# A change to a kernel

A Trainium2 kernel in Tile. Each change is traced through the code before it is run; then its result is given, and at the end why.

## The inputs

From the reference program:

~~~python
D_MODEL = 2048
BATCH = 1
SEQ = 256
DEPTH = 2
N_EVEN = (DEPTH + 1) // 2
N_ODD = DEPTH // 2
EPS = 1e-6
D_FF = 4 * D_MODEL
GROUP_DIM = 128
D_A = D_MODEL // 2
D_B = D_MODEL - D_A
N_A_GROUPS = D_A // GROUP_DIM
CHUNK = 128
CONV_WIDTH = 31
D_AB_IN = 2 * D_A + 2 * D_B
N_HEADS = 16
Q_RANK = 512
KV_RANK = 512
NOPE_DIM = 128
ROPE_DIM = 64
V_DIM = 128
QK_DIM = NOPE_DIM + ROPE_DIM
D_MLA_IN = Q_RANK + KV_RANK + ROPE_DIM
ROPE_THETA = 10000.0
Q_BLOCK = 128
ATTN_SCALE = QK_DIM ** -0.5
kernel_name = "hybrid_sgu_conv_mla_adaln_trunk"
_drawn_inputs = setup_inputs
def setup_inputs(seed: int = 0) -> dict:
    key = jax.random.key(seed)
    ks = jax.random.split(key, 32)
    f = jnp.float32
    nrm = lambda k, shp, sc: jax.random.normal(k, shp, f) * sc
    d = D_MODEL
    return {
        "x": nrm(ks[0], (BATCH, SEQ, d), 1.0),
        "c": nrm(ks[1], (BATCH, d), 1.0),
        "norm1_g": 1.0 + nrm(ks[2], (DEPTH, d), 0.02),
        "norm2_g": 1.0 + nrm(ks[3], (DEPTH, d), 0.02),
        "ada_w": nrm(ks[4], (DEPTH, d, 6 * d), 0.5 * d ** -0.5),
        "ada_b": nrm(ks[5], (DEPTH, 6 * d), 0.01),
        "mlp_w1": nrm(ks[6], (DEPTH, d, D_FF), d ** -0.5),
        "mlp_w2": nrm(ks[7], (DEPTH, D_FF, d), D_FF ** -0.5),
        "ab_w_in": nrm(ks[8], (N_EVEN, d, D_AB_IN), d ** -0.5),
        "sgu_norm_g": 1.0 + nrm(ks[9], (N_EVEN, N_A_GROUPS, GROUP_DIM), 0.02),
        "sgu_w": nrm(ks[10], (N_EVEN, N_A_GROUPS, CHUNK, CHUNK), CHUNK ** -0.5),
        "sgu_b": 1.0 + nrm(ks[11], (N_EVEN, N_A_GROUPS, CHUNK), 0.02),
        "conv_w": nrm(ks[12], (N_EVEN, CONV_WIDTH, D_B), CONV_WIDTH ** -0.5),
        "conv_b": nrm(ks[13], (N_EVEN, D_B), 0.01),
        "conv_ln_g": 1.0 + nrm(ks[14], (N_EVEN, D_B), 0.02),
        "conv_ln_b": nrm(ks[15], (N_EVEN, D_B), 0.01),
        "ab_w_out": nrm(ks[16], (N_EVEN, D_A + D_B, d), (D_A + D_B) ** -0.5),
        "mla_w_in": nrm(ks[17], (N_ODD, d, D_MLA_IN), d ** -0.5),
        "mla_q_norm_g": 1.0 + nrm(ks[18], (N_ODD, Q_RANK), 0.02),
        "mla_kv_norm_g": 1.0 + nrm(ks[19], (N_ODD, KV_RANK), 0.02),
        "mla_w_uq": nrm(ks[20], (N_ODD, Q_RANK, N_HEADS * QK_DIM), Q_RANK ** -0.5),
        "mla_w_ukv": nrm(ks[21], (N_ODD, KV_RANK, N_HEADS * (NOPE_DIM + V_DIM)), KV_RANK ** -0.5),
        "mla_q_head_g": 1.0 + nrm(ks[22], (N_ODD, QK_DIM), 0.02),
        "mla_k_head_g": 1.0 + nrm(ks[23], (N_ODD, QK_DIM), 0.02),
        "mla_w_out": nrm(ks[24], (N_ODD, N_HEADS * V_DIM, d), (N_HEADS * V_DIM) ** -0.5),
    }
def setup_inputs(seed=0):
    import zlib
    import numpy as np
    out = dict(_drawn_inputs(seed))
    spreads = {}
    factors = {'norm1_g': 8.0,
     'norm2_g': 4.595,
     'sgu_norm_g': 24.179,
     'sgu_b': 8.0,
     'conv_b': 64.0,
     'conv_ln_g': 64.0,
     'conv_ln_b': 64.0,
     'mla_q_norm_g': 30.126,
     'mla_kv_norm_g': 34.966,
     'mla_q_head_g': 31.25,
     'mla_k_head_g': 27.158}
    for name, (base, spread) in spreads.items():
        noise = np.random.default_rng([zlib.crc32(name.encode()), seed]).standard_normal(out[name].shape)
        drawn = base * np.exp(spread * noise) if base else spread * noise
        out[name] = __import__('jax').numpy.asarray(drawn.astype(out[name].dtype))
    for name, factor in factors.items():
        out[name] = (out[name] * factor).astype(out[name].dtype)
    return out
~~~

## The kernel

This version passes the check below. Parts that the changes do not touch are left out, as marked.

~~~python
from contextlib import ExitStack
import numpy as np
import concourse.bass as bass
import concourse.tile as tile
from concourse import mybir
from concourse.masks import make_identity
F32 = mybir.dt.float32
F32R = mybir.dt.float32r
I32 = mybir.dt.int32
AF = mybir.ActivationFunctionType
ALU = mybir.AluOpType
AX = mybir.AxisListType
P = 128
D = 2048
T = 256
NH = T // P
KB = D // P
DFF = 8192
EPS = 1e-6
DA = 1024
CONV_W = 31
PAD = CONV_W - 1
HEADS = 16
NOPE = 128
ROPE = 64
QK = NOPE + ROPE
VD = 128
QR = 512
KVR = 512
# ... lines 30 to 37 stand in the diff
    def __init__(self, ctx, tc, t):
        self.tc, self.nc, self.t = tc, tc.nc, t
        pool = lambda n, b, **k: ctx.enter_context(tc.tile_pool(name=n, bufs=b, **k))
        self.const = pool("const", 1)
        self.raw = pool("raw", 4)
        self.wh = pool("wh", 3)
        self.wl = pool("wl", 2)
        self.act = pool("act", 4)
        self.tmp = pool("tmp", 6)
        self.ext = pool("ext", 1)
# ... lines 48 to 62 stand in the diff
        nc.vector.tensor_scalar(out.bitcast(I32), v.bitcast(I32), -0.5, float(0x5F3759DF), op0=ALU.mult, op1=ALU.add)
        pool, tag = (self.small, "nr") if n <= 16 else (self.tmp, "t512")
        a = pool.tile([P, 2, n], F32, tag=tag, name="nr")
        w, b = a[:, 0, :], a[:, 1, :]
        def square_times(f):
            if n == 1:
                nc.vector.scalar_tensor_tensor(w, out, f, out, op0=ALU.mult, op1=ALU.mult)
# ... lines 70 to 74 left out
        nc.vector.scalar_tensor_tensor(w, w, -10 / 3, w, op0=ALU.add, op1=ALU.mult)
        nc.vector.scalar_tensor_tensor(out, w, 5.0, out, op0=ALU.add, op1=ALU.mult)
        square_times(b)
        nc.vector.scalar_tensor_tensor(out, w, 1.5 * 3 / 8, out, op0=ALU.add, op1=ALU.mult)
    def split(self, src, hi, lo, engine=None):
        self.nc.scalar.copy(hi, src)
        (engine or self.nc.vector).tensor_tensor(lo, src, hi.bitcast(F32), op=ALU.subtract)
    def act_pair(self, nkb, name):
        hi = self.act.tile([P, nkb, T], F32R, tag="act", name=name + "_h")
        lo = self.act.tile([P, nkb, T], F32R, tag="act", name=name + "_l")
        return hi, lo
    def transpose4(self, srcs):
        ps = self.tr.tile([P, 512], F32, tag="tr", name="trp")
        for i, s in enumerate(srcs):
            w = s.shape[-1]
            self.nc.tensor.transpose(ps[:w, i * P : i * P + s.shape[0]], s, self.ident[: s.shape[0], : s.shape[0]])
        return ps
    def wraw(self, w, k0, nk, n0, nw, whole=False):
        pool, tag = (self.wh, "wh") if whole else (self.raw, "raw")
        raw = pool.tile([P, 4, 512], F32, tag=tag, name="raw")
        if nw > 512:
            raw = raw.rearrange("p a n -> p (a n)")
            self.nc.sync.dma_start(raw[:, :nw], w[k0 * P : (k0 + 1) * P, n0 : n0 + nw])
        else:
            self.nc.sync.dma_start(
                raw[:, :nk, :nw],
                w[k0 * P : (k0 + nk) * P, n0 : n0 + nw].rearrange("(a p) n -> p a n", p=P),
            )
        return raw
    def wtile(self, w, k0, nk, n0, nw):
        raw = self.wraw(w, k0, nk, n0, nw)
        hi = self.wh.tile([P, 4, 512], F32R, tag="wh", name="wh")
        lo = self.wl.tile([P, 4, 512], F32R, tag="wl", name="wl")
        engine = self.nc.gpsimd if self.first else None
        self.split(raw[:, :nk, :nw], hi[:, :nk, :nw], lo[:, :nk, :nw], engine)
        self.first = max(0, self.first - 1)
        self.side_work(nk * nw / 2048)
        return hi, lo
    def side_work(self, size=1.0):
        if self.hold:
            return
        if self.ada_queue:
            self.ada_credit += self.ada_queue[0][0] * size
# ... lines 118 to 134 stand in the diff
        ps = self.psum2()
        for g in range(0, nkb - 8 if skew else nkb, 4):
            self.gemm_part(ps, x, xk0, w, k0, g, nkb, n0, nw)
        if skew:
            self.gemm_part(ps, x, xk0, w, k0, nkb - 8, nkb, n0, nw, 2)
        return ps
    def gemm_part(self, ps, x, xk0, w, k0, g, nkb, n0, nw, tiles=1, between=None):
        nc = self.nc
        xh, xl = x
        ws = [self.wtile(w, k0 + g + 4 * i, min(4, nkb - g - 4 * i), n0, nw) for i in range(tiles)]
        for h in range(NH):
            o = ps[h][:, :nw]
            for k in range(g, min(g + 4 * tiles, nkb)):
                first, last = k == 0, k == nkb - 1
                hi, lo = ws[(k - g) // 4]
                i = (k - g) % 4
                a = xh[:, xk0 + k, h * P : (h + 1) * P]
                b = xl[:, xk0 + k, h * P : (h + 1) * P]
                nc.tensor.matmul(o, a, hi[:, i, :nw], start=first, stop=False)
                nc.tensor.matmul(o, a, lo[:, i, :nw], start=False, stop=False)
                nc.tensor.matmul(o, b, hi[:, i, :nw], start=False, stop=last)
            if between and h == 0:
                between()
    def gemm_quarter(self, units, x, q, paired):
        ws = []
        for u, (ps, w, n0, nw) in enumerate(units):
            if u == paired:
                self.unit_halves(units[:u], ws, x, q)
            ws.append(self.wtile(w, 4 * q, 4, n0, nw))
            if u >= paired:
                self.unit_halves(units[u : u + 1], ws[u:], x, q)
    def unit_halves(self, units, ws, x, q):
        nc = self.nc
        xh, xl = x
        for h in range(NH):
            for (ps, _, _, nw), (hi, lo) in zip(units, ws):
                o = ps[h][:, :nw]
                for i in range(4):
# ... lines 173 to 177 left out
                    nc.tensor.matmul(o, b, hi[:, i, :nw], start=False, stop=k == KB - 1)
    def ada_finish_col(self, out, layer, j, q, acc):
        nc = self.nc
        ps = self.transpose4([acc[:, i * P : (i + 1) * P] for i in range(4)])
        o = out[:, 4 * q : 4 * q + 4]
        nc.vector.tensor_reduce(o, ps.rearrange("p (a b) -> p a b", a=4), axis=AX.X, op=ALU.add)
        b0 = layer * 96 + j * KB + 4 * q
        nc.vector.tensor_tensor(o, o, self.ada_b[:, b0 : b0 + 4], op=ALU.add)
    def ada_col(self, layer, j):
        nc = self.nc
        box = {}
        def step(kb):
            raw = self.wraw(self.t["ada_w"][layer], kb, 1, j * D, D)
            if kb == 0:
                acc = box["acc"] = self.tmp.tile([P, D], F32, tag="acc", name="acc", bufs=1)
                nc.vector.tensor_scalar(acc, raw, self.cT[:, 0:1], None, op0=ALU.mult)
                return
            acc = box["acc"]
            nc.vector.scalar_tensor_tensor(acc, raw, self.cT[:, kb : kb + 1], acc, op0=ALU.mult, op1=ALU.add)
            if kb == KB - 1:
                out = self.const.tile([P, KB], F32, tag=f"mod{layer}{j}", name=f"mod{layer}{j}")
                for q in range(4):
# ... lines 200 to 232 stand in the diff
        def step(q, i, g):
            if (q, i, g) == (0, 0, 0):
                for j in (j0, j0 + 1):
                    self.mod[layer, j] = self.const.tile([P, KB], F32, tag=f"mod{layer}{j}", name=f"mod{layer}{j}")
            if g == 0:
                box["acc"] = self.tr.tile([P, 512], F32, tag="tr", name="adap")
            acc = box["acc"]
            raw = self.wraw(self.t["ada_w"][layer], 4 * g, 4, (j0 + i) * D + q * 512, 512)
            for k in range(4):
                rows = slice(32 * k, 32 * k + 32)
                nc.tensor.matmul(acc[rows], self.cT[:, 4 * g + k : 4 * g + k + 1].broadcast_to([P, 32]), raw[:, k, :], start=g == 0, stop=g == 3)
            if g == 3:
                rows = self.tmp.tile([P, 512], F32, tag="t512", name="adar")
                self.last = nc.scalar.copy(rows, acc).ins
                ps = self.tr.tile([P, 512], F32, tag="tr", name="adac")
                for k in range(4):
                    nc.tensor.matmul(ps[:, k : k + 1], rows[:, k * P : (k + 1) * P], self.sel, start=True, stop=True)
                b0 = layer * 96 + (j0 + i) * KB + 4 * q
                nc.vector.tensor_tensor(
                    self.mod[layer, j0 + i][:, 4 * q : 4 * q + 4], ps[:, :4], self.ada_b[:, b0 : b0 + 4], op=ALU.add
                )
                if i == 1:
# ... lines 255 to 271 stand in the diff
            c = self.cT[:, kb : kb + 1]
            if side is None:
                nc.vector.scalar_tensor_tensor(acc, raw, c, acc, op0=ALU.mult, op1=ALU.add)
# ... lines 275 to 281 stand in the diff
            out = self.tmp.tile([P, D], F32, tag="gate", name="gate", bufs=1)
            for q in range(4):
                ps = self.tr.tile([P, 512], F32, tag="tr", name="gps")
                hi, lo = (self.tmp.tile([P, 512], F32R, tag="t512", name="g" + n) for n in "hl")
                self.split(box["acc"][:, q * 512 : (q + 1) * 512], hi, lo)
                nc.tensor.matmul(ps, self.onesr, hi, start=True, stop=False)
                nc.tensor.matmul(ps, self.onesr, lo, start=False, stop=True)
                nc.scalar.copy(out[:, q * 512 : (q + 1) * 512], ps)
            self.mod[layer, j] = out
        return [lambda kb=kb: step(kb) for kb in range(KB)] + [finish]
    def at_end(self, last):
        self.hold = last
        return last
    def ada_more(self, rate, *lists):
        for l in lists:
            self.ada_queue.extend((rate, step) for step in l)
    def ada_steps(self, n):
        for _ in range(n):
            self.ada_queue.pop(0)[1]()
    def ada_until(self, done):
        while not done():
            self.ada_queue.pop(0)[1]()
    def sum_squares(self, h, c):
        nc = self.nc
        junk = self.tmp.tile([P, 512], F32, tag="t512", name="junk")
        nc.scalar.activation(junk, self.x[h][:, c * 512 : (c + 1) * 512], AF.Square, accum_out=self.ssq[h][:, c : c + 1])
    def x_rstd(self, h):
        nc = self.nc
        v = self.small.tile([P, 1], F32, tag="v", name="v")
        nc.vector.tensor_reduce(v, self.ssq[h], axis=AX.X, op=ALU.add)
        nc.vector.tensor_scalar(v, v, 1.0 / D, EPS, op0=ALU.mult, op1=ALU.add)
# ... lines 313 to 315 left out
    def norm_t(self, h, q, r):
        xn = self.tmp.tile([P, 512], F32, tag="t512", name="xn")
        self.nc.vector.tensor_scalar(xn, self.x[h][:, q * 512 : (q + 1) * 512], r, None, op0=ALU.mult)
        return self.transpose4([xn[:, i * P : (i + 1) * P] for i in range(4)])
    def norm_start(self, layer, which):
        A = self.const.tile([P, KB], F32, tag=f"A{layer}{which}", name="A")
        S = self.mod[layer, 3 * which]
        sc = self.mod[layer, 3 * which + 1]
        g = self.normg[which][:, layer * KB : (layer + 1) * KB]
        r = [self.x_rstd(h) for h in range(NH)]
        def quarter(q):
            qs = slice(4 * q, 4 * q + 4)
            self.nc.vector.scalar_tensor_tensor(A[:, qs], sc[:, qs], 1.0, g[:, qs], op0=ALU.add, op1=ALU.mult)
            for h in range(NH):
                yield h, self.norm_t(h, q, r[h]), [(S[:, k : k + 1], A[:, k : k + 1]) for k in range(4 * q, 4 * q + 4)]
        return quarter
    def norm_quarter(self, quarter, q, pair):
        nc = self.nc
        hi, lo = pair
        for h, ps, cols in quarter(q):
            full = self.tmp.tile([P, 4, P], F32, tag="t512", name="full")
            for i, (b, a) in enumerate(cols):
                nc.scalar.activation(full[:, i, :], ps[:, i * P : (i + 1) * P], AF.Identity, bias=b, scale=a)
            sl = (slice(None), slice(4 * q, 4 * q + 4), slice(h * P, (h + 1) * P))
            nc.vector.tensor_copy(hi[sl], full)
            nc.vector.tensor_tensor(lo[sl], full, hi[sl].bitcast(F32), op=ALU.subtract)
    def norm_mod(self, layer, which):
        pair = self.act_pair(KB, f"h{layer}{which}")
        quarter = self.norm_start(layer, which)
        for q in range(4):
            self.norm_quarter(quarter, q, pair)
        return pair
    def gated(self, src, gate, h, c):
        nc = self.nc
        t = self.tmp.tile([P, 512], F32, tag="t512", name="rt")
        xs = self.x[h][:, c * 512 : (c + 1) * 512]
        nc.vector.tensor_tensor(t, src, gate[:, c * 512 : (c + 1) * 512], op=ALU.mult)
        nc.vector.tensor_tensor(xs, xs, t, op=ALU.add)
    def residual(self, ps, gate, c, last, part=None):
        nc = self.nc
        for h in range(NH):
            t = self.tmp.tile([P, 512], F32, tag="t512", name="rt")
            xs = self.x[h][:, c * 512 : (c + 1) * 512]
            src = ps[h]
            if part is not None:
                nc.vector.tensor_tensor(t, src, part(h), op=ALU.add)
                src = t
            nc.vector.tensor_tensor(t, src, gate[:, c * 512 : (c + 1) * 512], op=ALU.mult)
            nc.vector.tensor_tensor(xs, xs, t, op=ALU.add)
            if last == "norm":
                self.sum_squares(h, c)
            elif last == "out":
                nc.scalar.dma_start(self.t["out"][h * P : (h + 1) * P, c * 512 : (c + 1) * 512], xs)
    def mlp(self, layer, last):
        nc = self.nc
        w1, w2 = self.t["mlp_w1"][layer], self.t["mlp_w2"][layer]
        FB = 2048
        x = self.act_pair(KB, f"h{layer}1")
        self.ada_until(lambda: all((layer, j) in self.mod for j in (3, 4)))
# ... lines 375 to 381 stand in the diff
                self.norm_quarter(quarter, q, x)
            if q >= AHEAD:
                units = [(ps, w1, u * 512, 512) for u, ps in enumerate(started)]
                self.gemm_quarter(units, x, q - AHEAD, 2 if q == AHEAD else 0)
                self.hold = False
        y0 = self.ext.tile([P, D], F32, tag="e9", name="y0")
        y1 = [self.ext.tile([P, D // 2], F32, tag=f"e4{i}", name=f"y1{i}") for i in "ab"]
# ... lines 389 to 391 left out
        for fb in range(DFF // FB):
            hh, hl = self.act_pair(FB // P, f"f{layer}{fb}")
            for u in range(FB // 512):
                ps = started.pop(0) if started else self.gemm(x, 0, w1, 0, KB, fb * FB + u * 512, 512)
                for h in range(NH):
                    r = self.tmp.tile([P, 512], F32, tag="t512", name="relu")
                    nc.scalar.activation(r, ps[h], AF.Relu)
                    s = self.tmp.tile([P, 512], F32, tag="t512", name="sq")
# ... lines 400 to 403 left out
            for c in range(4):
                last_block = fb == DFF // FB - 1
                if last_block and c == 3:
                    for h in range(NH):
                        self.gated(y(h, c), self.mod[layer, 5], h, c)
                ps = self.gemm((hh, hl), 0, w2, fb * (FB // P), FB // P, c * 512, 512, self.at_end(c == 3 and fb == DFF // FB - 1))
                if fb == DFF // FB - 1:
                    self.residual(ps, self.mod[layer, 5], c, last, (lambda h: y(h, c)) if c < 3 else None)
                    continue
                for h in range(NH):
                    if fb == 0:
                        nc.scalar.copy(y(h, c), ps[h])
                    else:
                        nc.vector.tensor_tensor(y(h, c), ps[h], y(h, c), op=ALU.add)
    def even(self, layer):
# ... lines 419 to 458 stand in the diff
                a = self.tmp.tile([P, 512], F32, tag="t512", name="a")
                nc.scalar.copy(a, pa[h])
                out.append(a)
            return out
        def glu(j, pa, pg):
            for h in range(NH):
                a = pa[h]
                s = self.tmp.tile([P, 512], F32, tag="t512", name="sg")
                nc.scalar.activation(s, pg[h], AF.Sigmoid)
                nc.vector.tensor_tensor(a, a, s, op=ALU.mult)
# ... lines 469 to 499 stand in the diff
                q = self.tmp.tile([P, 4, P], F32, tag="t512", name="vq")
                nc.scalar.activation(q, vs, AF.Square)
                nc.vector.tensor_reduce(ssv[:, h, 4 * j : 4 * j + 4], q, axis=AX.X, op=ALU.add)
        rv = self.small.tile([P, NH, 8], F32, tag="rv", name="rv")
        nc.vector.tensor_scalar(ssv, ssv, 1.0 / P, EPS, op0=ALU.mult, op1=ALU.add)
        self.rsqrt(rv.rearrange("p a b -> p (a b)"), ssv.rearrange("p a b -> p (a b)"))
        for h in range(NH):
            for g in range(8):
                nc.vector.scalar_tensor_tensor(
# ... lines 509 to 522 stand in the diff
                pm = self.tr.tile([P, 512], F32, tag="tr", name="pm")
                for i in range(4):
                    g = 4 * j + i
                    nc.tensor.matmul(pm[:, i * P : (i + 1) * P], self.wsT[:, g, :], va[h][:, g, :], start=True, stop=True)
                for i in range(4):
                    g = 4 * j + i
                    nc.vector.scalar_tensor_tensor(
                        ua[h][:, g, :], pm[:, i * P : (i + 1) * P], self.vecs[:, 88 + g : 89 + g], ua[h][:, g, :], op0=ALU.add, op1=ALU.mult
# ... lines 531 to 534 left out
        wo = t["ab_w_out"][e]
        def layer_norm():
            stat = self.tr.tile([P, 512], F32, tag="tr", name="stat")
            for b in range(8):
                nc.tensor.matmul(stat[:, :T], self.ones, cv[:, b, :], start=b == 0, stop=b == 7)
            mu = self.tmp.tile([P, T], F32, tag="mu", name="mu", bufs=2)
            nc.vector.tensor_scalar(mu, stat[:, :T], 1.0 / DA, None, op0=ALU.mult)
            halves = [slice(0, 4), slice(4, 8)]
            for s in halves:
                nc.vector.tensor_tensor(cv[:, s], cv[:, s], mu.unsqueeze(1).broadcast_to([P, 4, T]), op=ALU.subtract)
                nc.scalar.activation(sq[:, s], cv[:, s], AF.Square)
            stat2 = self.tr.tile([P, 512], F32, tag="tr", name="stat2")
            for b in range(8):
                nc.tensor.matmul(stat2[:, :T], self.ones, sq[:, b, :], start=b == 0, stop=b == 7)
            var = self.tmp.tile([P, T], F32, tag="mu", name="var", bufs=2)
            nc.vector.tensor_scalar(var, stat2[:, :T], 1.0 / DA, EPS, op0=ALU.mult, op1=ALU.add)
            rs = self.tmp.tile([P, T], F32, tag="rs", name="rs", bufs=1)
            self.rsqrt(rs, var)
            for s in halves:
                nc.vector.tensor_tensor(cv[:, s], cv[:, s], rs.unsqueeze(1).broadcast_to([P, 4, T]), op=ALU.mult)
                for b in range(s.start, s.stop):
                    nc.scalar.activation(
# ... lines 557 to 571 stand in the diff
                    self.gemm_part(pss[c], cat, 0, wo, 0, g, KB, c * 512, 512)
            else:
                pss.append(self.gemm(cat, 0, wo, 0, KB, c * 512, 512))
            self.residual(pss[c], self.mod[layer, 2], c, "norm")
    def rms_columns(self, srcs):
        nc = self.nc
        n = len(srcs)
        ss = self.small.tile([P, n], F32, tag="rss", name="rss")
        for i, s in enumerate(srcs):
            w = s.shape[-1]
            junk = self.tmp.tile([P, w], F32, tag="t512", name="rj")
            nc.scalar.activation(junk, s, AF.Square, accum_out=ss[:, i : i + 1])
        i = 0
        while i < n:
            j, w = i, srcs[i].shape[-1]
            while j < n and srcs[j].shape[-1] == w:
                j += 1
            nc.vector.tensor_scalar(ss[:, i:j], ss[:, i:j], 1.0 / w, EPS, op0=ALU.mult, op1=ALU.add)
# ... lines 590 to 593 left out
    def low_rank(self, src, r, gcol, pair, k0, h):
        nc = self.nc
        xn = self.tmp.tile([P, 512], F32, tag="t512", name="lxn")
        nc.vector.tensor_scalar(xn, src, r, None, op0=ALU.mult)
        ps = self.transpose4([xn[:, i * P : (i + 1) * P] for i in range(4)])
        full = self.tmp.tile([P, 4, P], F32, tag="t512", name="lfull")
        for i in range(4):
            nc.scalar.activation(full[:, i, :], ps[:, i * P : (i + 1) * P], AF.Copy, scale=self.vecs[:, gcol + i : gcol + i + 1])
# ... lines 602 to 604 left out
    def rope(self, out, src, tab, n):
        nc = self.nc
        bc = lambda a, w: a.unsqueeze(1).broadcast_to([P, n, w])
        u = self.tmp.tile([P, n, ROPE], F32, tag="t512", name="ropeu")
# ... lines 609 to 612 left out
    def odd(self, layer):
# ... lines 614 to 623 left out
        cT = (cTt[:, 0], cTt[:, 1])
# ... lines 625 to 639 left out
            krn = self.tmp.tile([P, 1, ROPE], F32, tag="t512", name="krn")
            nc.vector.tensor_scalar(krn[:, 0, :], ckv[h][:, KVR:], r[:, 2 + h : 3 + h], None, op0=ALU.mult)
            kd = self.tmp.tile([P, 2, ROPE], F32, tag="t512", name="krd")
# ... lines 643 to 660 left out
                    junk = self.tmp.tile([P, src.shape[-1]], F32, tag="t512", name="hj")
                    nc.scalar.activation(junk, src[:, h, i], AF.Square, accum_out=stats[c][:, s, h, i : i + 1])
        def keys_values(c, ps):
            for h in range(NH):
                pv = ps[h].rearrange("p (a b) -> p a b", a=2)
                nc.scalar.copy(ks[:, h], pv[:, :, :NOPE])
                nc.scalar.copy(Vs[c % 3][:, :, h, :], pv[:, :, NOPE:])
            squares(c, 0, ks)
        def queries(c, ps):
            for h in range(NH):
                nc.scalar.copy(qs[:, h], ps[h][:, : 2 * QK].rearrange("p (a b) -> p a b", a=2))
            squares(c, 1, qs[:, :, :, :NOPE])
            squares(c, 2, qs[:, :, :, NOPE:])
        def normalized(c):
            f = "p s h a -> p (s h a)"
            ss = stats.pop(c)
            for sl, w in ((slice(0, 2), NOPE), (slice(2, 3), ROPE)):
                nc.vector.tensor_scalar(ss[:, sl], ss[:, sl], 1.0 / w, EPS, op0=ALU.mult, op1=ALU.add)
            r = self.small.tile([P, 3, NH, 2], F32, tag="hr", name="hr")
            self.rsqrt(r.rearrange(f), ss.rearrange(f))
            for s, v in ((0, ks), (1, qs[:, :, :, :NOPE]), (2, qs[:, :, :, NOPE:])):
                nc.vector.tensor_tensor(v, v, r[:, s].unsqueeze(3).broadcast_to([P, NH, 2, v.shape[-1]]), op=ALU.mult)
            qr = qs[:, :, :, NOPE:]
            tab = lambda o, w: self.qtabs[:, :, o : o + w].unsqueeze(2).broadcast_to([P, NH, 2, w])
            u = self.tmp.tile([P, NH, 2, ROPE], F32, tag="t512", name="qru")
# ... lines 686 to 688 left out
            nc.vector.tensor_tensor(qro, qro, u, op=ALU.add)
        def transposed(c):
            pt = self.transpose4([ks[:, h, i] for i in range(2) for h in range(NH)])
            nc.scalar.copy(kTs[c % 2], pt.rearrange("p (a t) -> p a t", a=2))
            pt = self.transpose4([qs[:, h, i, :NOPE] for i in range(2) for h in range(NH)])
            nc.scalar.activation(qbuf[:, c % 2, : 2 * T], pt, AF.Copy, scale=self.gqk)
            pr = self.transpose4([qro[:, h].rearrange("p a b -> p (a b)") for h in range(NH)])
            nc.vector.tensor_copy(qbuf[:, c % 2, 2 * T :], pr[:, :T])
        def scores(c):
            qn = qbuf[:, c % 2, : 2 * T].rearrange("p (a b) -> p a b", a=2)
            qr = qbuf[:, c % 2, 2 * T :]
# ... lines 700 to 706 stand in the diff
                    nc.tensor.matmul(sc[:, off : off + nk], qn[:, i, qsl], kTs[c % 2][:, i, :nk], start=False, stop=False)
                    nc.tensor.matmul(sc[:, off : off + nk], qr[rows, qsl], krT[rows, :nk], start=False, stop=qb == 0)
                m = self.small.tile([P, 2], F32, tag="m", name="m")
                nc.vector.tensor_reduce(m[:, 0:1], sc[:, :T], axis=AX.X, op=ALU.max, negate=True)
                nc.vector.tensor_reduce(m[:, 1:2], sc[:, T : T + P], axis=AX.X, op=ALU.max, negate=True)
                s = self.tmp.tile([P, 384], F32, tag="t512", name="s")
                z = self.small.tile([P, 2], F32, tag="z", name="z")
                nc.scalar.activation(s[:, :T], sc[:, :T], AF.Exp, bias=m[:, 0:1], accum_out=z[:, 0:1])
                nc.scalar.activation(s[:, T:], sc[:, T : T + P], AF.Exp, bias=m[:, 1:2], accum_out=z[:, 1:2])
# ... lines 716 to 718 left out
                out.append(s)
            return out
        def weights_t(ss):
            out = []
            for s in ss:
                pt = self.transpose4([s[:, T:], s[:, :P], s[:, P:T]])
                pT = self.tmp.tile([P, 384], F32, tag="t512", name="pT")
                nc.scalar.copy(pT, pt[:, :384])
                out.append(pT)
# ... lines 728 to 734 stand in the diff
                nc.tensor.matmul(po[:, i, P:], V[:, i, 1, :], pT[:, 2 * P :], start=False, stop=True)
            sl = (slice(None), slice(2 * c, 2 * c + 2))
            self.split(po, oh[sl], ol[sl])
        n = HEADS // 2
        ss, pTs = {}, {}
        def softmaxed(c):
            if c >= 0:
                pTs[c] = weights_t(ss.pop(c))
        for c in range(n + 2):
            if c < n:
                pkv = self.gemm(cT, 4, wukv, 0, 4, c * 512, 512)
            if 0 <= c - 1 < n:
                transposed(c - 1)
            if c < n:
                keys_values(c, pkv)
                pq = self.psum2()
                self.gemm_part(pq, cT, 0, wuq, 0, 0, 4, c * 2 * QK, 2 * QK, 1, lambda: softmaxed(c - 2))
# ... lines 752 to 755 left out
            if c >= 2:
                attend(c - 2, pTs.pop(c - 2))
            if 0 <= c - 1 < n:
                ss[c - 1] = scores(c - 1)
        for c in range(4):
            ps = self.gemm((oh, ol), 0, wout, 0, KB, c * 512, 512, self.at_end(c == 3))
            self.residual(ps, self.mod[layer, 2], c, "norm")
    def setup(self):
        nc, t = self.nc, self.t
        c = self.const
        self.ident = c.tile([P, P], F32, name="ident")
        make_identity(nc, self.ident)
        crow = self.tmp.tile([16, 2, P], F32, tag="t512", name="crow")
        nc.sync.dma_start(crow[:, 0], t["c"].rearrange("a (k p) -> (a k) p", p=P))
        nc.scalar.activation(crow[:, 1], crow[:, 0], AF.Silu)
        ps = self.transpose4([crow[:, 1]])
        self.cT = c.tile([P, KB], F32, name="cT")
# ... lines 773 to 775 left out
        one = self.tmp.tile([P, P], F32, tag="t512", name="one")
# ... lines 777 to 780 left out
        vr = self.tmp.tile([P, 3, P], F32, tag="t512", name="vr")
# ... lines 782 to 798 left out
        self.mod = {}
# ... lines 800 to 808 left out
    def setup_vectors(self):
        nc, c, vr = self.nc, self.const, self.vr
        ps = self.transpose4([vr[:106, 0], vr[:96, 1], vr[:96, 2]])
        self.vecs = c.tile([P, 112], F32, name="vecs")
        nc.vector.tensor_copy(self.vecs[:, :106], ps[:, :106])
        self.ada_b = c.tile([P, 192], F32, name="ada_b")
# ... lines 815 to 820 left out
    def setup_even(self):
        nc, t, c = self.nc, self.t, self.const
        self.convw = c.tile([P, 8, CONV_W], F32, name="convw")
        cw = t["conv_w"][0].rearrange("w (b p) -> w b p", p=P)
        for j in range(4):
            r = self.tmp.tile([62, P], F32, tag="t512", name="cwr")
# ... lines 827 to 836 left out
            ws = self.tmp.tile([P, 4, P], F32, tag="t512", name="ws")
# ... lines 838 to 866 left out
    def run(self):
# ... lines 868 to 872 left out
        scale = self.ada_col(1, 4)
# ... lines 874 to 907 left out
~~~

## The check

Each version is built for the chip and then run in the instruction-level simulator with its race detector on. The run must end, and the outputs must be finite and agree with the reference within bounds. A version can fail by a data race, a semaphore race, a deadlock, NaN or inf, wrong values, a read of memory that it has not written, or a refusal by the build. The simulator fills memory that was never written with NaN and refuses most reads of bytes that still belong to an earlier tile. Tile gives a tile its slot at its first write; tiles of one tag take their slots in the order in which the code first writes them, while other ready work may be reordered; a deadlock over slots is found when the kernel is built.

## Change 1, to the kernel above

~~~diff
--- before.py
+++ after.py
@@ -30,8 +30,7 @@
 SCALE = QK**-0.5
 X_AT, V_AT = 4, 6
 AHEAD = 1
-R0, R1, R2, R4 = 1.2, 0.8, 0.75, 0.4
-RA, NA = 2.5, 4
+RA, RB, R2, R4 = 8 / 3, 2.0, 0.75, 0.4
 R3, R5, R6 = 0.3, 6, 0.9
 NEG = -(2.0**100)
 class Trunk:
@@ -48,15 +47,20 @@
         self.small = pool("small", 3)
         self.mm = pool("mm", 4, space=bass.MemoryType.PSUM)
         self.tr = pool("tr", 2, space=bass.MemoryType.PSUM)
-        self.ms = pool("ms", 2, space=bass.MemoryType.PSUM)
+        self.ms = pool("ms", 1, space=bass.MemoryType.PSUM)
         self.ada_queue = []
         self.ada_credit = 0.0
         self.conv_queue = []
         self.hold = False
         self.first = 0
-        self.conv_rate = 10
-        self.conv_y = {}
+        self.conv_acc = {}
+        self.turn = 0
         self.quarters = {}
+    def bank(self, i, shape=(P, 512)):
+        return self.ms.tile(list(shape), F32, tag=f"ms{i}", name=f"ms{i}")
+    def next_bank(self, shape=(P, 512)):
+        self.turn ^= 1
+        return self.bank(self.turn, shape)
     def rsqrt(self, out, v):
         nc = self.nc
         n = v.shape[-1]
@@ -118,17 +122,9 @@
         while self.ada_queue and self.ada_credit >= 1:
             self.ada_credit -= 1
             self.ada_queue.pop(0)[1]()
-        for _ in range(min(self.conv_rate, len(self.conv_queue))):
-            self.conv_queue.pop(0)()
-    def gemm32(self, ps, x, w, g, n0):
-        raw = self.wraw(w, 4 * g, 4, n0, 512, whole=True)
-        self.side_work()
-        for h in range(NH):
-            for k in range(4):
-                self.nc.tensor.matmul(
-                    ps[h], x[:, 4 * g + k, h * P : (h + 1) * P], raw[:, k, :],
-                    start=g + k == 0, stop=4 * g + k == KB - 1,
-                )
+        for queue, rate in self.conv_queue:
+            for _ in range(min(rate, len(queue))):
+                queue.pop(0)()
     def psum2(self):
         return [self.mm.tile([P, 512], F32, tag="mm", name=f"mm{h}") for h in range(NH)]
     def gemm(self, x, xk0, w, k0, nkb, n0, nw, skew=False):
@@ -200,33 +196,6 @@
                     self.ada_finish_col(out, layer, j, q, acc[:, q * 512 : (q + 1) * 512])
                 self.mod[layer, j] = out
         return [lambda kb=kb: step(kb) for kb in range(KB)]
-    def ada_quarters(self, layer, j0, side=None, aided=0):
-        nc = self.nc
-        box = {}
-        def step(q, g, i):
-            if (q, g, i) == (0, 0, 0):
-                box["acc"] = self.tmp.tile([P, 2, 2, 512], F32, tag="acc", name="accq", bufs=1)
-                for j in (j0, j0 + 1):
-                    self.mod[layer, j] = self.const.tile([P, KB], F32, tag=f"mod{layer}{j}", name=f"mod{layer}{j}")
-            acc = box["acc"][:, q % 2, i, :]
-            raw = self.wraw(self.t["ada_w"][layer], 4 * g, 4, (j0 + i) * D + q * 512, 512)
-            for k in range(4):
-                c = self.cT[:, 4 * g + k : 4 * g + k + 1]
-                if q < aided:
-                    prod = acc if g + k == 0 else side[:, D + k * 512 : D + (k + 1) * 512]
-                    nc.scalar.activation(prod, raw[:, k, :], AF.Copy, scale=c)
-                    if g + k:
-                        nc.gpsimd.tensor_tensor(acc, acc, prod, op=ALU.add)
-                elif g + k == 0:
-                    nc.vector.tensor_scalar(acc, raw[:, k, :], c, None, op0=ALU.mult)
-                else:
-                    self.last = nc.vector.scalar_tensor_tensor(acc, raw[:, k, :], c, acc, op0=ALU.mult, op1=ALU.add).ins
-            if g == 3:
-                self.ada_finish_col(self.mod[layer, j0 + i], layer, j0 + i, q, acc)
-                if i == 1:
-                    self.quarters[layer, j0] = q + 1
-        self.quarters[layer, j0] = 0
-        return [lambda q=q, g=g, i=i: step(q, g, i) for q in range(4) for g in range(4) for i in range(2)]
     def ada_quarters_pe(self, layer, j0):
         nc = self.nc
         box = {}
@@ -255,17 +224,42 @@
                     self.quarters[layer, j0] = q + 1
         self.quarters[layer, j0] = 0
         return [lambda q=q, g=g, i=i: step(q, i, g) for q in range(4) for i in range(2) for g in range(4)]
-    def ada_row(self, layer, j, side=None):
+    def ada_col_pe(self, layer, j):
         nc = self.nc
         box = {}
         def step(kb):
             raw = self.wraw(self.t["ada_w"][layer], kb, 1, j * D, D)
             if kb == 0:
-                if side is None:
-                    acc = self.tmp.tile([P, D], F32, tag="acc", name="acc", bufs=1)
-                else:
-                    acc = side[:, :D]
-                box["acc"] = acc
+                box["acc"] = self.bank(1)
+            acc = box["acc"]
+            for s in range(4):
+                nc.tensor.matmul(
+                    acc[32 * s : 32 * s + 32], self.cT[:, kb : kb + 1].broadcast_to([P, 32]),
+                    raw[:, s * 512 : (s + 1) * 512], start=kb == 0, stop=kb == KB - 1,
+                )
+            if kb == KB - 1:
+                rows = self.tmp.tile([P, 512], F32, tag="t512", name="adar")
+                nc.scalar.copy(rows, acc)
+                ps = self.tr.tile([P, 512], F32, tag="tr", name="adac")
+                firsts = self.ident.rearrange("p (a b) -> p a b", b=32)[:, :, 0]
+                for b in range(4):
+                    nc.tensor.matmul(ps[:, 4 * b : 4 * b + 4], rows[:, b * P : (b + 1) * P], firsts, start=True, stop=True)
+                out = self.const.tile([P, KB], F32, tag=f"mod{layer}{j}", name=f"mod{layer}{j}")
+                b0 = layer * 96 + j * KB
+                turn = "p (s b) -> p b s"
+                nc.vector.tensor_tensor(
+                    out.rearrange(turn, b=4), ps[:, :KB].rearrange("p (b s) -> p b s", b=4),
+                    self.ada_b[:, b0 : b0 + KB].rearrange(turn, b=4), op=ALU.add,
+                )
+                self.mod[layer, j] = out
+        return [lambda kb=kb: step(kb) for kb in range(KB)]
+    def ada_row(self, layer, j, side=None):
+        nc = self.nc
+        box = {}
+        def step(kb):
+            raw = self.wraw(self.t["ada_w"][layer], kb, 1, j * D, D)
+            if kb == 0:
+                acc = box["acc"] = self.tmp.tile([P, D], F32, tag="acc", name="acc", bufs=1)
                 nc.gpsimd.memset(acc, 0.0)
                 nc.scalar.dma_start(acc[0:1, :], self.t["ada_b"][layer : layer + 1, j * D : (j + 1) * D])
             acc = box["acc"]
@@ -275,7 +269,7 @@
             else:
                 for i in range(2):
                     sl = slice(i * 1024, (i + 1) * 1024)
-                    prod = side[:, D + i * 1024 : D + (i + 1) * 1024]
+                    prod = side[:, i * 1024 : (i + 1) * 1024]
                     nc.scalar.activation(prod, raw[:, sl], AF.Copy, scale=c)
                     nc.gpsimd.tensor_tensor(acc[:, sl], acc[:, sl], prod, op=ALU.add)
         def finish():
@@ -375,7 +369,7 @@
         quarter = self.norm_start(layer, 1)
         self.first = 2 if layer == 1 else 0
         self.hold = self.hold and layer > 0
-        started = [self.psum2(), self.psum2(), [self.ms.tile([P, 512], F32, tag="ms", name=f"ms{h}") for h in range(NH)]]
+        started = [self.psum2(), self.psum2(), [self.bank(h) for h in range(NH)]]
         for q in range(4 + AHEAD):
             if q < 4:
                 self.ada_until(lambda: self.quarters.get((layer, 3), 4) > q)
@@ -419,40 +413,28 @@
         nc, t = self.nc, self.t
         e = layer // 2
         w = t["ab_w_in"][e]
-        x = self.act.tile([P, KB, T], F32, tag="act", name="x0")
-        side = self.act.tile([P, 2 * D], F32, tag="act", name="side")
+        x = self.act_pair(KB, "x0")
+        self.ada_more(RA, self.ada_quarters_pe(layer, 0))
+        self.ada_steps(3)
         self.setup_vectors()
-        self.ada_more(8 / 3, self.ada_quarters_pe(layer, 0))
-        self.ada_steps(X_AT)
+        self.ada_steps(1)
         self.setup_x()
         self.ada_until(lambda: self.quarters[layer, 0] > 0)
-        with self.tc.issue_after(self.last):
-            quarter = self.norm_start(layer, 0)
+        quarter = self.norm_start(layer, 0)
         ypad = self.ext.tile([P, 8, PAD + T], F32, tag="e9", name="ypad")
         nc.gpsimd.memset(ypad[:, :, :PAD], 0.0)
         cvsq = self.act.tile([P, 2, 8, T], F32, tag="act", name="cvsq")
         cv, sq = cvsq[:, 0], cvsq[:, 1]
-        pa, pg = self.psum2(), self.psum2()
-        pa1 = [self.ms.tile([P, 512], F32, tag="ms", name=f"pa1{h}") for h in range(NH)]
+        pa, pg, pa1 = self.psum2(), self.psum2(), [self.bank(h) for h in range(NH)]
         for q in range(4):
             self.ada_until(lambda: self.quarters[layer, 0] > q)
-            for h, ps, cols in quarter(q):
-                for i, (b, a) in enumerate(cols):
-                    nc.scalar.activation(
-                        x[:, 4 * q + i, h * P : (h + 1) * P], ps[:, i * P : (i + 1) * P], AF.Identity, bias=b, scale=a
-                    )
-            self.gemm32(pa, x, w, q, 2 * DA)
-            self.gemm32(pg, x, w, q, 3 * DA)
-            self.gemm32(pa1, x, w, q, 2 * DA + 512)
+            self.norm_quarter(quarter, q, x)
+            self.gemm_quarter([(pa, w, 2 * DA, 512), (pg, w, 3 * DA, 512), (pa1, w, 2 * DA + 512, 512)], x, q, 0)
         self.setup_even()
-        g1, q34 = self.ada_row(layer, 2, side), self.ada_quarters(layer, 3, side, 1)
-        mixed = []
-        for i in range(16):
-            mixed += [g1[i]] + ([q34.pop(0)] if i % 2 else [])
-        mixed.append(g1[16])
-        self.ada_more(R0, mixed)
-        self.ada_more(RA, q34[:NA])
-        self.ada_more(R1, q34[NA:])
+        g1 = self.ada_row(layer, 2, sq.rearrange("p a b -> p (a b)"))
+        s2 = self.ada_col_pe(layer, 3) + self.ada_col_pe(layer, 4)
+        mixed = [step for three in zip(s2[0::2], s2[1::2], g1) for step in three] + [g1[16]]
+        self.ada_more(RB, mixed)
         def taken(pa):
             out = []
             for h in range(NH):
@@ -469,31 +451,41 @@
                 pt = self.transpose4([a[:, i * P : (i + 1) * P] for i in range(4)]).rearrange("p (a b) -> p a b", a=4)
                 nc.scalar.copy(ypad[:, 4 * j : 4 * j + 4, PAD + h * P : PAD + (h + 1) * P], pt)
             def tap(b, k):
-                if k == 0:
-                    self.conv_y[b] = self.ms.tile([P, PAD + T], F32, tag="ms", name="yp")
-                    nc.scalar.copy(self.conv_y[b], ypad[:, b, :])
-                o, y, wk = cv[:, b, :], self.conv_y[b][:, k : k + T], self.convw[:, b, k : k + 1]
+                if k == 0 and b % 2 == 0:
+                    self.conv_acc[b // 2] = self.bank(0, (P, 2, T))
+                i, y, wk = self.conv_acc[b // 2][:, b % 2], ypad[:, b, k : k + T], self.convw[:, b, k : k + 1]
+                o = i if k < CONV_W - 1 else cv[:, b, :]
                 if k == 0:
                     nc.vector.tensor_scalar(o, y, wk, self.vecs[:, 64 + b : 65 + b], op0=ALU.mult, op1=ALU.add)
                 else:
-                    nc.vector.scalar_tensor_tensor(o, y, wk, o, op0=ALU.mult, op1=ALU.add)
+                    nc.vector.scalar_tensor_tensor(o, y, wk, i, op0=ALU.mult, op1=ALU.add)
+            def aided(b, k):
+                prod = cv[:, b : b + 2, :] if k == 0 else self.tmp.tile([P, 2, T], F32, tag="t512", name="cvp")
+                for i in range(2):
+                    y, wk = ypad[:, b + i, k : k + T], self.convw[:, b + i, k : k + 1]
+                    if k == 0:
+                        nc.scalar.activation(prod[:, i], y, AF.Identity, bias=self.vecs[:, 64 + b + i : 65 + b + i], scale=wk)
+                    else:
+                        nc.scalar.activation(prod[:, i], y, AF.Copy, scale=wk)
+                if k:
+                    nc.gpsimd.tensor_tensor(cv[:, b : b + 2, :], cv[:, b : b + 2, :], prod, op=ALU.add)
             for b in range(4 * j, 4 * j + 4, 2):
                 for k in range(CONV_W):
+                    if b == 6:
+                        self.conv_queue[1][0].append(lambda k=k: aided(6, k))
+                        continue
                     for i in range(2):
-                        self.conv_queue.append(lambda b=b + i, k=k: tap(b, k))
+                        self.conv_queue[0][0].append(lambda b=b + i, k=k: tap(b, k))
+        self.conv_queue = [([], 8), ([], 2)]
         a0, a1 = taken(pa), taken(pa1)
         glu(0, a0, pg)
-        pg = self.psum2()
-        for g in range(4):
-            self.gemm32(pg, x, w, g, 3 * DA + 512)
+        pg = self.gemm(x, 0, w, 0, KB, 3 * DA + 512, 512)
         glu(1, a1, pg)
         vu = self.act.tile([P, 2, NH, 8, P], F32, tag="act", name="vu")
         va, ua = [vu[:, 0, h] for h in range(NH)], [vu[:, 1, h] for h in range(NH)]
         ssv = self.small.tile([P, NH, 8], F32, tag="ssv", name="ssv")
         for j in range(2):
-            pv = self.psum2()
-            for g in range(4):
-                self.gemm32(pv, x, w, g, DA + j * 512)
+            pv = self.gemm(x, 0, w, 0, KB, DA + j * 512, 512)
             for h in range(NH):
                 vs = va[h][:, 4 * j : 4 * j + 4, :]
                 nc.scalar.activation(vs, pv[h].rearrange("p (a b) -> p a b", a=4), AF.Gelu_apprx_tanh)
@@ -509,14 +501,11 @@
                     va[h][:, g, :], va[h][:, g, :], rv[:, h, g : g + 1], self.sgug[:, g * P : (g + 1) * P], op0=ALU.mult, op1=ALU.mult
                 )
         for j in range(2):
-            pu = self.psum2()
-            for g in range(4):
-                self.gemm32(pu, x, w, g, j * 512)
+            pu = self.gemm(x, 0, w, 0, KB, j * 512, 512)
             for h in range(NH):
                 nc.scalar.activation(
                     ua[h][:, 4 * j : 4 * j + 4, :], pu[h].rearrange("p (a b) -> p a b", a=4), AF.Gelu_apprx_tanh
                 )
-        self.ada_until(lambda: (layer, 2) in self.mod and self.quarters[layer, 3] >= 1)
         hh, hl = self.act_pair(KB, "cat")
         for h in range(NH):
             for j in range(2):
@@ -557,15 +546,18 @@
                         cv[:, b, :], cv[:, b, :], AF.Silu, bias=self.vecs[:, 80 + b : 81 + b], scale=self.vecs[:, 72 + b : 73 + b]
                     )
                 self.split(cv[:, s], hh[:, 8 + s.start : 8 + s.stop], hl[:, 8 + s.start : 8 + s.stop])
-        pss = [self.psum2(), self.psum2(), [self.ms.tile([P, 512], F32, tag="ms", name=f"ms{h}") for h in range(NH)]]
+        pss = []
         cat = (hh, hl)
-        for c, ps in enumerate(pss):
+        for c in range(3):
             if c == 0:
-                while self.conv_queue:
-                    self.conv_queue.pop(0)()
+                self.ada_until(lambda: (layer, 2) in self.mod)
+                for queue, _ in self.conv_queue:
+                    while queue:
+                        queue.pop(0)()
                 layer_norm()
+            pss.append(self.psum2() if c < 2 else [self.bank(h) for h in range(NH)])
             for g in (0, 4):
-                self.gemm_part(ps, cat, 0, wo, 0, g, KB, c * 512, 512)
+                self.gemm_part(pss[c], cat, 0, wo, 0, g, KB, c * 512, 512)
         for c in range(4):
             if c < 3:
                 for g in (8, 12):
@@ -700,7 +692,7 @@
             out = []
             for i in range(2):
                 rows = slice(i * ROPE, (i + 1) * ROPE)
-                sc = self.ms.tile([P, 512], F32, tag="ms", name="sc")
+                sc = self.next_bank()
                 nc.tensor.matmul(sc[:, : T + P], self.identr, self.mask, start=True, stop=False)
                 for qb, off, nk in ((1, 0, T), (0, T, P)):
                     qsl = slice(qb * P, (qb + 1) * P)
@@ -728,7 +720,7 @@
             return out
         def attend(c, pTs):
             V = Vs[c % 3]
-            po = self.ms.tile([P, 2, T], F32, tag="ms", name="po")
+            po = self.next_bank((P, 2, T))
             for i, pT in enumerate(pTs):
                 nc.tensor.matmul(po[:, i, :P], V[:, i, 0, :], pT[:, :P], start=True, stop=True)
                 nc.tensor.matmul(po[:, i, P:], V[:, i, 0, :], pT[:, P : 2 * P], start=True, stop=False)
~~~

### Trace

1. The diff, hunk by hunk.
   - Constants: R0, R1, NA go. RA = 8/3, RB = 2.0.
   - PSUM pool `ms`: one tag with 2 buffers becomes tags `ms0` and `ms1` with 1 each. `bank` and `next_bank` are added.
   - `side_work` walks a list of (queue, rate). `gemm32` and `ada_quarters` go.
   - `ada_col_pe` is new (bank 1, `tr`, `t512`). `ada_row` always accumulates in tag `acc` and puts products in `side[:, 0:2048]`.
   - `mlp`: `started[2]` is banks 0 and 1.
   - `even`: x becomes an F32R pair, `side` goes, and three ada steps precede `setup_vectors`. Conv taps accumulate in bank 0, `aided` covers blocks 6 and 7, and `pss` is allocated lazily.
   - `odd`: `sc` and `po` use `next_bank`.

2. PSUM count. mm has 4, tr 2, ms0 1 and ms1 1, so 8 banks, which is the chip's number. A `(P, 2, T)` tile is 2·256·4 = 2048 bytes, one bank.

3. Names. Does any printed line still use a removed name? The printed code uses RA and RB, `quarters`, `ada_quarters_pe` and `last`. `quarters.get((0, 3), 4)` now returns 4, which is above every q < 4, so the loop in `mlp` ends. Lines 874 to 907 of `run` are left out; nothing is concluded from them.

4. Act slots. Tag `act` has 4 slots of 16 KiB. First writes come in the order x0_h, x0_l, then cvsq and vu in some order, then cat_h, cat_l. Could cat wait on itself? The last readers of x0 are the `gemm` calls for pu, coded before any cat write, and nothing in them needs cat. The old `side` slot has become x0_l, so the total is unchanged. The later pair h01 needs cvsq and vu free: both are read last by the mixing and `layer_norm`, ahead of it.

5. Tag `tr` around the early steps. Three steps leave `adap` open after g = 0, 1, 2. `setup_vectors` then takes a `tr` tile through `transpose4`. Does that lock? `adap` holds one slot; the transpose takes the other and the copies out of it free it. Slots come from a free pool, so the next tile takes the freed one. Step 4 (g = 3) copies `adap`, takes `adac`, and reads `self.ada_b`, which `setup_vectors` has written by then. That explains the 3 + 1 split, and the order holds. Part of `setup_vectors` is left out.

6. Quarter loop. Each quarter has three `wtile` calls with nk·nw/2048 = 1, at rate 8/3, so 8 steps: exactly one quarter of `ada_quarters_pe`. `ada_until` covers any rounding. `gemm_quarter` with paired = 0 makes `units[:0]` an empty call, then each weight pair is used at once, so tag `wh` (3) and `wl` (2) suffice. The x pair is written by `norm_quarter` for quarter q before `unit_halves` reads k = 4q..4q+3.

7. Bank 1. pa1[1] is read by `taken(pa1)`. `ada_more(RB, mixed)` stands before that line, so could an ada step overwrite it first? Steps run only from `side_work` or `ada_until`, and the next `wtile` is in the pg gemm after `taken`. The release of pa1[1] also gates the new tile. Column 3 holds bank 1 for 16 steps, then its `scalar.copy` frees it for column 4. `pss[2]` asks for bank 1 only at c = 2, after `ada_until`.

8. The mixed list. s2 has 32 steps and g1 17; zip gives 16 triples, then `g1[16]` is the finish. `ada_until((0, 2) in mod)` therefore ends only when all 49 steps have run, so columns 3 and 4 exist too.

9. `ada_col_pe` arithmetic. For s = 0..3 the output partitions are 32s..32s+31, and `start` at kb = 0 falls on four different quadrants. The Trainium skill's PSUM page says the bits are cleared per bank and written quadrant, so no group clears another. `rows[32s, b*128+m]` is column s·512 + b·128 + m, block 4s + b. `firsts` is ident columns 0, 32, 64, 96, thus ps[m, 4b+s] picks row 32s. The output view "p (s b) -> p b s" puts it at 4s + b, and `ada_b` is viewed alike. s = 3, b = 2 gives block 14 on both sides. The four final matmuls each start and stop, in disjoint columns, so a cleared bit harms nothing.

10. `ada_row` side. `sq` is 8·256 = 2048 floats; products use 0:1024 and 1024:2048. Who else writes sq? Only `layer_norm`, called after `ada_until`, and Tile orders the overlap. The `acc` tag has one user in the mixed list, as the columns now accumulate in PSUM. `finish` reads it last.

11. Conv in bank 0. The queue for j = 0 is b = 0,1 alternately for k = 0..30, then 2,3; j = 1 adds 4,5. tap(0,0) allocates the bank and writes half 0; tap(1,0) writes half 1. Middle: k = 15 reads and writes the same half. Last: k = 30 reads the bank and writes `cv`. tap(2,0) then takes a new tile after tap(1,30). A block never interleaves with the next pair. On operands, `y` is SBUF and `i` the only PSUM tensor input; the PSUM page allows one, and the write is fp32. pa1[0] is read by `taken` before any tap. The taps read `ypad` columns k to k+255, up to 285 of 286: pad memset, rest copied for both h before the queueing.

12. `aided(6, k)`: k = 0 writes cv[:, 6:8] with bias columns 70 and 71; k = 1..30 write a fresh `t512` product, both halves, before the gpsimd add. Everything is in SBUF, so GpSimd may take it. `t512` use is one tile at a time, and a1's two tiles are held only while this queue is empty.

13. Drain at c = 0. 186 taps, of which 20·8 at most have run, and 31 aided are emptied before `layer_norm`; all eight cv blocks are complete. `pss` lists c = 0, 1 in four mm slots, c = 2 in the banks, whose conv tile is finished.

14. `odd`: turn gives banks alternately to sc, sc, po. Each `sc` is released by its own exponentials, not by a later bank tile, so no cycle arises. Removing `issue_after` takes away only an ordering hint; the data edges remain.

15. Weighing. The riskiest new access is the shared single-buffer bank 1 (pa1, columns 3 and 4, pss[2]); it is closed by `taken` preceding the next `wtile` and by `ada_until` preceding `pss[2]`. The open `adap` across `setup_vectors` is next, closed by the second `tr` slot. No printed line leads to a fault, so the forecast is a pass, with the left-out lines of `run` and `setup_vectors` as the remaining doubt.

Verdict before the run: it passes the check (chance of passing: 83 in 100).

### Result

The version passed the check. It also gave the right result on a Trainium2 chip.

## Why change 1 passed

A near version was refused by the build:

~~~text
ValueError: I-1252: Engine Pool is invalid for TensorScalarPtr instruction. Must be DVE. A scalar_tensor_tensor runs only on the Vector engine (DVE), and the compiler refuses the program. Use nc.vector.scalar_tensor_tensor
  line 115, in wtile: self.side_work(nk * nw / 2048)
  line 127, in side_work: queue.pop(0)()
  line 470, in <lambda>: lambda b=b + i, k=k: tap(b, k, nc.gpsimd if by_gpsimd else nc.vector)
  line 464, in tap: engine.scalar_tensor_tensor(o, y, wk, i, op0=ALU.mult, op1=ALU.add)
~~~

From that version to this one (the hunks that bear on the fault; 4 others are left out):

~~~diff
--- before.py
+++ after.py
@@ -451,24 +451,31 @@
                 pt = self.transpose4([a[:, i * P : (i + 1) * P] for i in range(4)]).rearrange("p (a b) -> p a b", a=4)
                 nc.scalar.copy(ypad[:, 4 * j : 4 * j + 4, PAD + h * P : PAD + (h + 1) * P], pt)
-            def tap(b, k, engine):
-                y, wk = ypad[:, b, k : k + T], self.convw[:, b, k : k + 1]
-                o = i = cv[:, b, :]
-                if engine is nc.vector:
-                    if k == 0 and b % 2 == 0:
-                        self.conv_acc[b // 2] = self.bank(0, (P, 2, T))
-                    i = self.conv_acc[b // 2][:, b % 2]
-                    o = i if k < CONV_W - 1 else o
+            def tap(b, k):
+                if k == 0 and b % 2 == 0:
+                    self.conv_acc[b // 2] = self.bank(0, (P, 2, T))
+                i, y, wk = self.conv_acc[b // 2][:, b % 2], ypad[:, b, k : k + T], self.convw[:, b, k : k + 1]
+                o = i if k < CONV_W - 1 else cv[:, b, :]
                 if k == 0:
-                    engine.tensor_scalar(o, y, wk, self.vecs[:, 64 + b : 65 + b], op0=ALU.mult, op1=ALU.add)
+                    nc.vector.tensor_scalar(o, y, wk, self.vecs[:, 64 + b : 65 + b], op0=ALU.mult, op1=ALU.add)
                 else:
-                    engine.scalar_tensor_tensor(o, y, wk, i, op0=ALU.mult, op1=ALU.add)
+                    nc.vector.scalar_tensor_tensor(o, y, wk, i, op0=ALU.mult, op1=ALU.add)
+            def aided(b, k):
+                prod = cv[:, b : b + 2, :] if k == 0 else self.tmp.tile([P, 2, T], F32, tag="t512", name="cvp")
+                for i in range(2):
+                    y, wk = ypad[:, b + i, k : k + T], self.convw[:, b + i, k : k + 1]
+                    if k == 0:
+                        nc.scalar.activation(prod[:, i], y, AF.Identity, bias=self.vecs[:, 64 + b + i : 65 + b + i], scale=wk)
+                    else:
+                        nc.scalar.activation(prod[:, i], y, AF.Copy, scale=wk)
+                if k:
+                    nc.gpsimd.tensor_tensor(cv[:, b : b + 2, :], cv[:, b : b + 2, :], prod, op=ALU.add)
             for b in range(4 * j, 4 * j + 4, 2):
-                by_gpsimd = b == 6
                 for k in range(CONV_W):
+                    if b == 6:
+                        self.conv_queue[1][0].append(lambda k=k: aided(6, k))
+                        continue
                     for i in range(2):
-                        self.conv_queue[by_gpsimd][0].append(
-                            lambda b=b + i, k=k: tap(b, k, nc.gpsimd if by_gpsimd else nc.vector)
-                        )
-        self.conv_queue = [([], 8), ([], 3)]
+                        self.conv_queue[0][0].append(lambda b=b + i, k=k: tap(b, k))
+        self.conv_queue = [([], 8), ([], 2)]
         a0, a1 = taken(pa), taken(pa1)
         glu(0, a0, pg)
~~~

The place most easily broken is the help given to the convolution for blocks 6 and 7. The near version sent these taps to Pool as `engine.scalar_tensor_tensor(o, y, wk, i, ...)` with `nc.gpsimd`. The build stopped there: "Engine Pool is invalid for TensorScalarPtr instruction. Must be DVE." The traceback ends in that line of `tap`.

The deciding rule comes from the message: `scalar_tensor_tensor` runs only on the Vector engine. Memory placement did not cause the refusal, because `cv`, `ypad` and `convw` are all in SBUF.

Here `tap` names `nc.vector` for each of its operations. `aided` splits the work: `nc.scalar.activation(prod[:, i], y, AF.Copy, scale=wk)` forms the product, and `nc.gpsimd.tensor_tensor(..., op=ALU.add)` adds it. That Pool operation already stands in the passing kernel, and the GPSIMD page describes a `TENSOR_TENSOR` add.

The split keeps the sum complete. `k == 0` writes `cv[:, 6:8]` with its bias, and 30 further calls add one full product tile each. The drain loop empties both queues before `layer_norm()`. Vector's running sum may sit in bank 0, since each tap has at most one PSUM tensor input (none at `k == 0`) and an fp32 output, as the PSUM page requires. Pool never touches that bank.

The trace in hindsight. The forecast was right. Steps 11 to 13 decided it: Vector taps in bank 0, a plain Pool add in SBUF, and 186 taps plus 31 `aided` calls finished before `layer_norm`.

Step 12 is false in "Everything is in SBUF, so GpSimd may take it": the near version's Pool taps were also all in SBUF and were refused; the operation must be legal too.

Step 7 is false in "Steps run only from `side_work` or `ada_until`": `ada_steps` pops steps as well, though its printed calls in `even` come before `mixed` is queued.

Steps 3 and 5 left doubts about hidden lines of `run` and `setup_vectors`; the pass settles them for this version.

To carry over. When elementwise work moves to GpSimd, check that the engine accepts that exact operation, as well as that its operands avoid PSUM: here the fused `scalar_tensor_tensor` was refused, while a ScalarE product followed by a Pool `tensor_tensor` add built and ran.
